# A change to a kernel

A Trainium2 kernel in Tile. Each change is traced through the code before it is run; then its result is given, and at the end why.

## The inputs

From the reference program:

~~~python
D_MODEL = 1024
BATCH = 1
SEQ = 512
DEPTH = 1
CTX_LEN = 256
GRID_W = 64
CHUNK = 64
EPS = 1e-6
A_HEADS = 8
A_DK = 128
A_DV = 128
A_CONV = 3
B_HEADS = 8
B_DK = 128
B_DV = 128
P_HEADS = 8
P_NKEYS = 128
P_EXPERTS = P_NKEYS * P_NKEYS
P_TOPK = 16
P_DQ = 128
P_BLOCK = 128
A_QKV = A_HEADS * (2 * A_DK + A_DV)
A_GATE = A_HEADS * A_DV
A_AB = 4 * A_HEADS
B_QK = B_HEADS * B_DK
B_V = B_HEADS * B_DV
MERGE_G = 2 * D_MODEL
SPLIT_IDX = (A_QKV,
             A_QKV + A_GATE,
             A_QKV + A_GATE + A_AB,
             A_QKV + A_GATE + A_AB + B_QK,
             A_QKV + A_GATE + A_AB + 3 * B_QK,
             A_QKV + A_GATE + A_AB + 3 * B_QK + B_V,
             A_QKV + A_GATE + A_AB + 3 * B_QK + 2 * B_V)
N_IN = A_QKV + A_GATE + A_AB + 3 * B_QK + 2 * B_V + MERGE_G
kernel_name = 'hybrid_gdn_hgrn2_peer_prefix_dit'
~~~

The reference program's inputs, by name, type and shape:

~~~text
x: float32 [1, 512, 1024]
c: float32 [1, 1024]
ctx: float32 [1, 256, 1024]
c_ctx: float32 [1024]
w_ada: float32 [1, 1024, 6144]
b_ada: float32 [1, 6144]
norm1_w: float32 [1, 1024]
w_in: float32 [1, 1024, 11296]
conv_w: float32 [1, 3, 3072]
a_log: float32 [1, 2, 8]
dt_bias: float32 [1, 2, 8]
gdn_norm_w: float32 [1, 128]
lb_logits: float32 [2, 1024]
hg_norm_w: float32 [1, 128]
w_pa: float32 [1, 1024, 1024]
w_pb: float32 [1, 1024, 1024]
w_o: float32 [1, 1024, 1024]
norm2_w: float32 [1, 1024]
w_query: float32 [1, 1024, 2048]
sub_keys: float32 [1, 8, 2, 128, 128]
expert_u: float32 [1, 16384, 1024]
expert_v: float32 [1, 16384, 1024]
final_norm_w: float32 [1024]
~~~

## The kernel

This version passes the check below. Parts that the changes do not touch are left out, as marked.

~~~python
import math
from itertools import chain
from contextlib import ExitStack
import concourse.bass as bass
import concourse.tile as tile
from concourse import mybir
from concourse.bass import IndirectOffsetOnAxis
F32 = mybir.dt.float32
F32R = mybir.dt.float32r
BF = mybir.dt.bfloat16
F16 = mybir.dt.float16
I32 = mybir.dt.int32
U32 = mybir.dt.uint32
AF = mybir.ActivationFunctionType
OP = mybir.AluOpType
AX = mybir.AxisListType.X
PSUM = bass.MemoryType.PSUM
DRAM = bass.MemoryType.DRAM
EPS = 1e-6
NL = 512
NCX = 256
NT = NL + NCX
D = 1024
KD = 8
NH = 8
NSEL = 128
NEG = -3.0e38
GSC = 32768.0
SEGS = ((0, 1, 16), (1, 2, 8), (2, 4, 8), (4, 8, 4), (8, 16, 1))
NCAND = sum((a1 - a0) * nb for a0, a1, nb in SEGS)
GT = 16
EG = 8
LA = 12
LD = 4
NS = 64
NR = 7
U0 = 7
UW = 23
GR = 0.9
UP = 3
UV = 16
UE = 2
TL = 2
GE = 1.0
F0 = 18
FH = 22
FL = 35
WS = 14
WF = 37
NFB = 10
SPB = 1
KB = 1
# ... lines 53 to 56 left out
CVB = 2
E2B = 1
def program(nc, tc, A, out, dbg=None):
    V, S, G, T, Y = nc.vector, nc.scalar, nc.gpsimd, nc.tensor, nc.sync
    top = ExitStack()
    const = top.enter_context(tc.tile_pool(name="const", bufs=1))
    rings = []
    RB = [RB0]
    RW = [RW0]
    dram = top.enter_context(tc.tile_pool(name="dram", bufs=1, space=DRAM))
    def show(name, ap):
        if dbg is not None:
            dbg(name, ap)
    def cst(shape, name, dt=F32):
        return const.tile(shape, dt, name=name)
    def bc(ap, n):
        return ap[:, :, None].to_broadcast([ap.shape[0], ap.shape[1], n])
    def bm(ap, n):
        return ap[:, None, :].to_broadcast([ap.shape[0], n, ap.shape[1]])
    def bcast_dram(src, n, off=0):
        return bass.AP(tensor=src.tensor, offset=src.offset + off, ap=[[0, 128], [1, n]])
    def wload(src, shape, eng=None, pool=None, bufs=None):
        raw = rings[-1].tile(shape, F32, name="wraw", bufs=RW[0])
        Y.dma_start(raw, src)
        bufs = bufs or RB[0]
        lo = (pool or rings[-1]).tile(shape, F32R, name="wlo", bufs=bufs)
        hi = (pool or rings[-1]).tile(shape, F32R, name="whi", bufs=bufs)
        S.copy(hi, raw)
        (eng or V).tensor_tensor(lo, raw, hi.bitcast(F32), op=OP.subtract)
        return hi, lo
    def mm3(o, Lh, Ll, Rh, Rl, first, last):
        T.matmul(o, Lh, Rh, start=first, stop=False)
        T.matmul(o, Lh, Rl, start=False, stop=False)
        T.matmul(o, Ll, Rh, start=False, stop=last)
    p12 = ExitStack()
    hp = p12.enter_context(tc.tile_pool(name="hp", bufs=1))
    rings.append(p12.enter_context(tc.tile_pool(name="ring", bufs=1)))
    def hct(shape, name, dt=F32):
        return hp.tile(shape, dt, name=name)
    ident = cst([128, 128], "ident")
    tri_f = hct([128, 128], "tri_f", F32R)
    tri_b = hct([128, 128], "tri_b", F32R)
    suf_f = hct([128, 128], "suf_f", F32R)
    suf_b = hct([128, 128], "suf_b", F32R)
    half1 = hct([128, 2, 128], "half1")
    ones1 = cst([128, 1], "ones1")
    m_st = [hct([128, 64], f"m_st{d}") for d in range(2)]
    m_in = [hct([128, 64], f"m_in{d}") for d in range(2)]
    m_in2 = hct([128, 2, 64], "m_in2")
    lvl2 = [hct([128, 2, 64], f"lvl2_{s}") for s in range(2)]
    dm4 = hct([128, 4, 16], "dm4")
    mk1 = hct([128, 16, 16], "mk1")
    i16 = hct([128, 16, 16], "i16")
    mhalf = cst([128, 16], "mhalf")
    V.memset(mhalf, -0.5)
# ... lines 112 to 116 left out
    tmp_ = tmpx.enter_context(tc.tile_pool(name="tmpc", bufs=1, side="right"))
    jp = tmp_.tile([128, 128], I32, name="jp")
    G.iota(jp, pattern=[[1, 128]], base=0, channel_multiplier=-1)
    V.tensor_scalar(ident, jp, 0.0, None, op0=OP.is_equal)
    j64 = tmp_.tile([128, 64], I32, name="j64")
    jl = tmp_.tile([128, 64], I32, name="jl")
    pl = tmp_.tile([128, 64], I32, name="pl")
    for h in range(2):
        s = slice(64 * h, 64 * h + 64)
        G.iota(j64[s], pattern=[[1, 64]], base=0, channel_multiplier=-1)
        G.iota(jl[s], pattern=[[1, 64]], base=0, channel_multiplier=0)
        G.iota(pl[s], pattern=[[0, 64]], base=0, channel_multiplier=1)
    V.tensor_scalar(m_st[0], j64, 0.0, None, op0=OP.is_lt)
    V.tensor_scalar(m_st[1], j64, 0.0, None, op0=OP.is_gt)
    V.tensor_scalar(m_in[0], j64, 0.0, None, op0=OP.is_ge)
    V.tensor_scalar(m_in[1], j64, 0.0, None, op0=OP.is_le)
    xr = tmp_.tile([128, 64], I32, name="xr")
    xf = tmp_.tile([128, 64], F32, name="xf")
    xg = tmp_.tile([128, 64], F32, name="xg")
    V.tensor_tensor(xr, jl, pl, op=OP.bitwise_xor)
# ... lines 137 to 145 left out
    r16 = tmp_.tile([128, 16, 16], I32, name="r16")
    o16 = tmp_.tile([128, 8, 2, 16], I32, name="o16")
    G.iota(r16, pattern=[[1, 16], [-1, 16]], base=0, channel_multiplier=0)
    G.iota(o16, pattern=[[0, 8], [1, 2], [0, 16]], base=0, channel_multiplier=0)
    V.tensor_scalar(i16, r16, 0.0, None, op0=OP.is_equal)
    V.tensor_scalar(mk1, r16, 1.0, None, op0=OP.is_equal)
    V.tensor_tensor(mk1, mk1, o16.rearrange("p a b c -> p (a b) c"), op=OP.mult)
    for h in range(2):
        s = slice(64 * h, 64 * h + 64)
        o = slice(64 - 64 * h, 128 - 64 * h)
        for t, m in ((tri_f, m_in[0]), (tri_b, m_in[1]), (suf_f, m_st[0]), (suf_b, m_st[1])):
            V.tensor_copy(t[s, s], m[s])
# ... lines 158 to 162 left out
    for nm, shp in (("cc", [128, KD, 2]), ("b_ada_c", [128, 48]), ("n1w", [128, KD]),
                    ("conv", [128, 24, 3]), ("gnw", [128, 1]), ("hnw", [128, 1])):
        small[nm] = cst(shp, nm)
        Y.dma_start(small[nm], A[nm])
    dtb = hct([128, 16], "dtb")
    Y.dma_start(dtb, bcast_dram(A["dtb"], 16))
    nA = hct([128, 16], "nA")
    Y.dma_start(nA, bcast_dram(A["alog"], 16))
    S.activation(nA, nA, AF.Exp)
    V.tensor_scalar(nA, nA, -1.0, None, op0=OP.mult)
    def rsqrt(dst, src, scale=1.0, eps=EPS):
        V.tensor_scalar(dst, src, scale, eps, op0=OP.mult, op1=OP.add)
        n = 1
        for x in dst.shape[1:]:
            n *= x
        G.tensor_tensor(dst, dst, mhalf[:dst.shape[0], :n], op=OP.pow)
    oaD = dram.tile([NH, 128, NL], F32, name="oaD")
    obD = dram.tile([NH, 128, NL], F32, name="obD")
    silc = hct([128, KD, 2], "silc")
    S.activation(silc, small["cc"], AF.Silu)
    sc1 = hct([128, 2, KD], "sc1")
    sh1 = hct([128, 2, KD], "sh1")
    ps = p12.enter_context(tc.tile_pool(name="ps", bufs=1, space=PSUM))
    hTx = ExitStack()
    phT = hTx.enter_context(tc.tile_pool(name="phT", bufs=1))
    hTh = phT.tile([128, KD, NT], F32R, name="hTh")
    hTl = phT.tile([128, KD, NT], F32R, name="hTl")
    def bank(shape, name):
        return ps.tile(shape, F32, name=name, tag="a", bufs=3)
    def quad():
        return ps.tile([128, 4, 128], F32, name="quad", tag="s", bufs=2)
    def pj(shape, name):
        return ps.tile(shape, F32, name=name, tag="pj", bufs=3)
    def proj(g, ctx):
        hi, lo = wload(A["w_c"][g], [128, KD, 128])
        r = [pj([128, NL], "pcl"), pj([128, NCX], "pcx") if ctx else None]
        for p, sl in zip(r, (slice(0, NL), slice(NL, NT))):
            if p is not None:
                for k in range(KD):
                    mm3(p, hi[:, k], lo[:, k], hTh[:, k, sl], hTl[:, k, sl], k == 0, k == KD - 1)
                    if k % 2:
                        yield
        return r
    def mixed(*gens):
        g = [[x[0], 0, x[1], True, len(x) > 2] for x in gens]
        while any(x[3] and not x[4] for x in g):
            x = min((x for x in g if x[3]), key=lambda x: (x[1] + 1) / x[2])
            x[1] += 1
            x[3] = next(x[0], x) is not x
            yield
    def weave(*gens):
        for _ in mixed(*gens):
            pass
    pgx = ExitStack()
    pg = pgx.enter_context(tc.tile_pool(name="pg", bufs=1))
    wab = pg.tile([128, KD, 32], F32, name="wab")
    wabh = pg.tile([128, KD, 128], F32R, name="wabh")
    wabl = pg.tile([128, KD, 128], F32R, name="wabl")
    for w in (wabh, wabl):
        G.tensor_scalar(w[:, :, 32:], bm(ident[:, 32:], KD), 0.0, None, op0=OP.mult)
    with tc.tile_pool(name="p0", bufs=1) as p0:
        ss = p0.tile([128, 6], F32, name="ss")
        rs = p0.tile([128, 6], F32, name="rs")
        xts = []
        for b in range(6):
            xt = p0.tile([128, D], F32, name="xt", bufs=6)
            Y.dma_start(xt, A["x_scan"][b * 128:(b + 1) * 128] if b < 4 else A["ctx"][(b - 4) * 128:(b - 3) * 128])
            scr = p0.tile([128, D], F32, name="scr")
            S.activation(scr, xt, AF.Square, accum_out=ss[:, b:b + 1])
            xts.append(xt)
        rsqrt(rs, ss, 1.0 / D)
        for b in range(6):
            V.tensor_scalar(xts[b], xts[b], rs[:, b:b + 1], None, op0=OP.mult)
        pad = [pj([128, NL], "pad") for _ in range(3)]
        part = [p0.tile([128, NL], F32, name=f"part{z}") for z in range(2)]
        for k in range(KD):
            w = p0.tile([128, 4, NL], F32, name="wada", bufs=5)
# ... lines 240 to 250 left out
        ar = p0.tile([2, 3, NL], F32, name="ar")
# ... lines 252 to 264 left out
        for k in range(KD):
            for z, bs in ((0, (0, 1, 2, 3)), (1, (4, 5))):
# ... lines 267 to 271 left out
                hf = p0.tile([128, NL], F32, name="hf", bufs=4)
# ... lines 273 to 277 left out
    def nat(ap):
        return ap.rearrange("p (c r) -> p r c", r=8)
# ... lines 280 to 285 left out
    def turned(t, p, steps, b0, n, x):
        sd, sb, sx = steps
        u = t[p:p + 64]
        return bass.AP(tensor=u.tensor, offset=u.offset + sd + (b0 + n - 1) * sb,
                       ap=[list(u.ap[0]), [-sd, 2], [-sb, n], [sx, x]])
    def slot(i, ctx):
        j = i // 2
        return (0, 4 + j if ctx else j) if i % 2 == 0 else (1, 5 - j if ctx else 3 - j)
    rowsD = dram.tile([16, NT], F32, name="rowsD")
    rowsE = dram.tile([16, 2, 6, 64], F32, name="rowsE")
    with pgx:
# ... lines 297 to 300 left out
        abT = pg.tile([32, NT], F32, name="abT")
# ... lines 302 to 306 left out
        ab = pg.tile([128, 6, 32], F32, name="ab")
        V.tensor_copy(ab, pt)
        show("ab", ab)
        z = pg.tile([128, 6, 16], F32, name="z")
        V.tensor_tensor(z, ab[:, :, 0:16], bm(dtb, 6), op=OP.add)
        e = pg.tile([128, 6, 16], F32, name="e")
        V.tensor_scalar(e, z, -1.0, None, op0=OP.mult)
        V.tensor_tensor(e, e, z, op=OP.min)
        S.activation(e, e, AF.Exp)
        w_ = pg.tile([128, 6, 16], F32, name="w_")
        V.tensor_scalar(w_, e, 2.0, None, op0=OP.add)
        V.reciprocal(w_, w_)
        V.tensor_mul(w_, w_, e)
        w2 = pg.tile([128, 6, 16], F32, name="w2")
        V.tensor_mul(w2, w_, w_)
        q = pg.tile([128, 6, 16], F32, name="q_")
# ... lines 323 to 325 left out
        V.scalar_tensor_tensor(q, q, 1.0, w_, op0=OP.add, op1=OP.mult)
        V.tensor_scalar(q, q, 2.0, None, op0=OP.mult)
        V.scalar_tensor_tensor(q, z, 0.0, q, op0=OP.max, op1=OP.add)
        g = pg.tile([128, 6, 16], F32, name="g")
        V.tensor_tensor(g, q, bm(nA, 6), op=OP.mult)
# ... lines 331 to 346 left out
        for d in range(2):
            pr = [quad(), quad()]
            rw = pg.tile([8, NT], F32, name="rw", bufs=2)
# ... lines 350 to 362 left out
    def blk(c, ctx):
        return (4 if ctx else 0) + c // 2, slice(64 * (c % 2), 64 * (c % 2) + 64), c % 2
    fillx = ExitStack()
    pf = fillx.enter_context(tc.tile_pool(name="pf", bufs=1, side="right"))
    spF = dram.tile([NH, 128, 2, NT], F32, name="spF")
    spV = dram.tile([NH, 128, NT], F32, name="spV")
    spQ = dram.tile([NH, 128, NL], F32, name="spQ")
    spG = dram.tile([NH, 128, NL], F32, name="spG")
    spM = dram.tile([16, 128, NL], F32, name="spM")
    spilled = []
    def spill(g, ctx, func, dst):
        pl, px = yield from proj(g, ctx)
        t = pf.tile([128, NT], F32, name="sp", bufs=SPB)
        S.activation(t[:, :NL], pl, func)
        if ctx:
            S.activation(t[:, NL:], px, func)
        S.dma_start(dst, t if ctx else t[:, :NL])
        spilled.append(g)
        yield
    fill = []
    for h in range(NH):
        fill += [spill(40 + 8 * d + h, True, AF.Copy, spF[h, :, d]) for d in range(2)]
        fill += [spill(56 + h, True, AF.Copy, spV[h]), spill(32 + h, False, AF.Silu, spQ[h]),
                 spill(64 + h, False, AF.Silu, spG[h])]
    fill += [spill(72 + m, False, AF.Copy, spM[m]) for m in range(16)]
    bgx = ExitStack()
    pbg = bgx.enter_context(tc.tile_pool(name="pbg", bufs=1, side="right"))
    rowD = dram.tile([4, D], F32, name="rowD")
    def ada_rows():
        cols = pbg.tile([128, 32], F32, name="cols")
        for q_ in range(4):
            for i in range(2):
                o = (2 + q_) * D + 512 * i
                acc = pbg.tile([128, 512], F32, name="bacc", bufs=1)
                for k in range(KD):
                    w = pbg.tile([128, 512], F32, name="bw", bufs=2)
# ... lines 399 to 404 left out
                    yield
                p = bank([128, 4], "pbg")
                for m in range(4):
                    T.matmul(p[:, m:m + 1], acc[:, m * 128:(m + 1) * 128], ones1, start=True, stop=True)
                V.tensor_tensor(cols[:, 8 * q_ + 4 * i:8 * q_ + 4 * i + 4], p,
                                small["b_ada_c"][:, 16 + 8 * q_ + 4 * i:20 + 8 * q_ + 4 * i], op=OP.add)
                yield
        p = bank([32, 128], "pbt")
        T.transpose(p, cols, ident)
        rows = pbg.tile([32, 128], F32, name="rows")
# ... lines 415 to 417 left out
    with tc.tile_pool(name="pA", bufs=1) as pA:
        gap = pA.tile([128, NT + 3], F32, name="gap")
# ... lines 420 to 422 left out
        prob = pA.tile([112, 16, 16], F32, name="prob")
        V.memset(prob, 0.0)
        WG = NT + 1
        TB = pA.tile([128, 2, 6, 128], F32, name="TB")
        G.memset(TB, 0.0)
        def diag(t, z):
            return t[64 * z:64 * z + 64, ..., 64 * z:64 * z + 64]
        H = [{} for _ in range(NH)]
        def col(b):
            return b * 128 + (1 if b >= 4 else 0)
        def head(t, h):
            return t.rearrange("p b (d h) -> p d b h", d=2)[:, :, :, h]
        def at(ap, o, *dims):
            return bass.AP(tensor=ap.tensor, offset=ap.offset + o, ap=[list(ap.ap[0])] + [list(x) for x in dims])
        def conv(dst, ci, ctx, turn=False):
            pl, px = yield from proj(ci, ctx)
            cw = small["conv"][:, ci]
            w = WG if ctx else NL
            S.copy(gap[:, 1:NL + 1].rearrange("p (r c) -> p r c", r=8), nat(pl))
            if ctx:
                S.copy(gap[:, NL + 2:NT + 2], px)
            cv = pA.tile([128, WG], F32, name="cv", bufs=CVB)
            S.activation(cv[:, :w], gap[:, 1:1 + w], AF.Copy, scale=cw[:, 1:2])
# ... lines 446 to 460 left out
        def norms(src, n):
            pn = bank([128, 8], "pn")
            sq = pA.tile([128, WG], F32, name="sq", tag="cv", bufs=CVB)
            S.activation(sq[:, :src.shape[1]], src, AF.Square)
            for b in range(n):
                T.matmul(pn[:, b:b + 1], sq[:, col(b):col(b) + 128], ones1, start=True, stop=True)
            r = pA.tile([128, n], F32, name=f"rn{n}", bufs=2)
            rsqrt(r, pn[:, :n])
            return r
        def ksl(kt, c, ctx):
            o = (NL + 1 if ctx else 0) + 64 * c
            return kt[:, o:o + 64]
        KT = [None] * NH
        GA = [None] * NH
        scanned = [0]
        def keys(h):
            KT[h] = pA.tile([128, WG], F32, name="kt", bufs=3)
            yield from conv(KT[h], 8 + h, True)
        def prepare(h):
            if h == 0:
                yield from keys(0)
            kt = KT[h]
            show(f"k{h}", kt)
            E_ = pA.tile([128, 2, 6, 64], F32, name="E_")
            for s_ in range(2):
# ... lines 486 to 489 left out
            S.activation(E_, E_, AF.Abs)
            S.activation(E_, E_, AF.Exp, scale=-1.0)
            yield
            rnk = bm(norms(kt, 6), 2)
            yield
            gl_ = bank([128, 6, 64], "gl_")
            for c in range(12):
                b, s, _ = blk(c % 8, c >= 8)
                T.matmul(gl_[s, b], ksl(kt, c % 8, c >= 8), ksl(kt, c % 8, c >= 8), start=True, stop=True)
            br = pA.tile([128, 3, 2, 6], F32, name="br", bufs=2)
            V.tensor_tensor(br[:, 0], head(beta, h), rnk, op=OP.mult)
            V.scalar_tensor_tensor(br[:, 1], br[:, 0], -1.0, rnk, op0=OP.mult, op1=OP.mult)
            V.scalar_tensor_tensor(br[:, 2], head(eg, h), -1.0, rnk, op0=OP.mult, op1=OP.mult)
            brS = pA.tile([128, 2, 6], F32, name="brS", bufs=2)
            V.tensor_copy(brS[0:64], br[0:64, 2])
            for b0, n in ((0, 4), (4, 2)):
                V.tensor_copy(brS[64:128, :, b0:b0 + n, None], turned(br[:, 2], 64, (6, 1, 0), b0, n, 1))
            qk = pA.tile([128, 2, 4, 64], F32, name="qk", bufs=2)
            G.tensor_tensor(qk, E_[:, :, :4], m_in2[:, :, None, :].to_broadcast([128, 2, 4, 64]), op=OP.mult)
            G.tensor_tensor(E_, E_, br[:, 1, :, :, None].to_broadcast([128, 2, 6, 64]), op=OP.mult)
            V.tensor_tensor(E_, E_, gl_[:, None].to_broadcast([128, 2, 6, 64]), op=OP.mult)
            C_ = pA.tile([128, 12, 4, 16], F32, name="C_", tag="L", bufs=3)
            Ev = E_.rearrange("p d b (q c) -> p (d b) q c", q=4)
            G.tensor_tensor(C_, Ev, dm4[:, None].to_broadcast([128, 12, 4, 16]), op=OP.mult)
            D16 = pA.tile([128, 2, 6, 16], F32, name="D16")
            V.reduce_sum(D16.rearrange("p d b c -> p (d b) c"), C_.rearrange("p a q c -> p a c q"), axis=AX)
            dd = dram.tile([2, 6, 128, 16], F32, name="dd", bufs=2)
            Y.dma_start(dd.rearrange("d b p c -> p d b c"), D16)
            Y.dma_start(prob[0:48], dd[0].rearrange("b (z r) c -> (b z) r c", r=16))
            praw = pA.tile([112, 16, 16], F32, name="praw")
# ... lines 520 to 522 left out
            XX = pA.tile([112, 2, 16, 16], F32, name="XX")
            X = XX[:, 0]
            V.tensor_tensor(X, prob, mk1[0:112], op=OP.mult)
            V.tensor_tensor(X, X, i16[0:112], op=OP.add)
            for s in (2, 4, 8):
                n = 8 // s
                t_ = pA.tile([112, 512], F32, name="t_")
                w_ = pA.tile([112, 64], F32, name="w_")
                tb = [t_[:, i * s ** 3:(i + 1) * s ** 3].rearrange("p (r c k) -> p r c k", r=s, c=s)
                      for i in range(n)]
                for i in range(n):
                    o = 34 * s * i
                    V.tensor_tensor(tb[i], at(prob, o + 16 * s, (16, s), (0, s), (1, s)),
                                    at(X, o, (0, s), (1, s), (16, s)), op=OP.mult)
                V.reduce_sum(w_[:, :n * s * s], t_[:, :n * s ** 3].rearrange("p (a k) -> p a k", k=s), axis=AX)
                for i in range(n):
                    o = 34 * s * i
                    V.tensor_tensor(tb[i], at(X, o + 17 * s, (16, s), (0, s), (1, s)),
                                    at(w_, s * s * i, (0, s), (1, s), (s, s)), op=OP.mult)
                    V.reduce_sum(at(X, o + 16 * s, (16, s), (1, s)), tb[i], axis=AX)
            S.copy(XX[:, 1], X.rearrange("p r c -> p c r"))
            XD = dram.tile([2, 2, 48, 256], F32, name="XD", bufs=2)
            Xv = XX.rearrange("p w r c -> p w (r c)")
# ... lines 546 to 549 left out
            qn = pA.tile([128, NL], F32, name="qn", bufs=1)
            yield from conv(qn, h, False)
            rnq = norms(qn, 4)
            gq_ = bank([128, 4, 64], "gq_")
            for c in range(8):
                b, s, _ = blk(c, False)
                T.matmul(gq_[s, b], ksl(kt, c, False), qn[:, c * 64:c * 64 + 64], start=True, stop=True)
            V.tensor_tensor(qk, qk, gq_[:, None].to_broadcast([128, 2, 4, 64]), op=OP.mult)
            yield
            vT = pA.tile([128, WG], F32, name="vT")
            yield from conv(vT, 16 + h, True, turn=True)
            ktm = pA.tile([128, 6, 128], F32, name="ktm", bufs=2)
            vtm = pA.tile([128, 6, 128], F32, name="vtm", bufs=2)
            for src, dst in ((kt, ktm), (vT, vtm)):
                for b0, b1 in ((4, 6), (0, 4)):
                    pk = bank([128, 4, 128], "pk")
                    for b in range(b0, b1):
                        T.transpose(pk[:, b - b0], src[:, col(b):col(b) + 128], ident)
                    S.copy(dst[:, b0:b1], pk[:, :b1 - b0])
                    yield
            yield from mixed((levels(h, E_, XD, br), 10), (ahead(h), 14))
            H[h] = (kt, qn, rnq, brS, qk, ktm, vtm, GA[h])
            yield
        def ahead(h):
            if h + 1 < NH:
                yield from keys(h + 1)
            pl, _ = yield from proj(24 + h, False)
            GA[h] = pA.tile([128, NL], F32, name="ga", bufs=2)
            S.activation(GA[h].rearrange("p (r c) -> p r c", r=8), nat(pl), AF.Silu)
            yield
        def levels(h, E_, XD, br):
            TT = []
            for w in range(2):
                t16 = pA.tile([128, 2, 6, 16], F32, name="t16", bufs=2)
# ... lines 584 to 586 left out
                full = pA.tile([128, 2, 6, 64], F32, name=f"T{w}", tag=f"T{w}", bufs=1)
                G.tensor_tensor(full.rearrange("p d b (q c) -> p (d b) q c", q=4),
                                t16.rearrange("p d b c -> p (d b) c")[:, :, None, :].to_broadcast([128, 12, 4, 16]),
                                dm4[:, None].to_broadcast([128, 12, 4, 16]), op=OP.mult)
                TT.append(full)
            Ti, Tt = TT
            for s_ in range(2):
                L = pA.tile([128, 2, 6, 64], F32, name="L", tag="L", bufs=3)
                G.tensor_tensor(L, E_, lvl2[s_][:, :, None, :].to_broadcast([128, 2, 6, 64]), op=OP.mult)
                for d in range(2):
                    w1 = bank([128, 6, 64], "w1")
                    for b in range(6):
                        for z in range(2):
                            s = slice(64 * z, 64 * z + 64)
                            T.matmul(w1[s, b], L[s, d, b], Tt[s, d, b], start=True, stop=True)
                    ws = pA.tile([128, 6, 64], F32, name="ws", bufs=2)
                    S.copy(ws, w1)
                    yield
                    z1 = bank([128, 6, 64], "z1")
                    for b in range(6):
                        for z in range(2):
                            s = slice(64 * z, 64 * z + 64)
                            T.matmul(z1[s, b], Ti[s, d, b], ws[s, b], start=True, stop=True)
                    if s_ == 0:
                        z2 = bank([128, 6, 64], "z2")
                        for b in range(6):
                            for z in range(2):
                                s = slice(64 * z, 64 * z + 64)
                                T.matmul(z2[s, b], ws[s, b], Ti[s, d, b], start=True, stop=True)
                        V.tensor_tensor(Ti[:, d], Ti[:, d], z2, op=OP.add)
# ... lines 617 to 625 left out
        def scan(h):
            kt, qn, rnq, brS, qk, ktm, vtm, ga = H[h]
            qd = pA.tile([128, 2, NL], F32, name="qd")
            Y.dma_start(qd, bass.AP(tensor=rowsD.tensor, offset=rowsD.offset + h * NT,
                                    ap=[[0, 128], [8 * NT, 2], [1, NL]]))
            S.activation(qd, qd, AF.Exp)
            G.tensor_tensor(qd, qd, bm(qn, 2), op=OP.mult)
            Sx = [pA.tile([128, 8, 128], F32, name="Sx", bufs=2) for d in range(2)]
            vn = pA.tile([128, 2, 4, 128], F32, name="vn")
            prev = [None, None]
            pair = [quad(), quad()]
            for st in range(12):
# ... lines 638 to 642 left out
                C = []
                for d in range(2):
                    c = order[d][0 if ctx else 1][i]
                    b, s, hf = blk(c, ctx)
                    C.append((b, s, hf))
                    if prev[d] is not None:
                        T.matmul(here[s, 0], ksl(kt, c, ctx), prev[d], start=True, stop=True)
                if prev[0] is None:
                    tmp = vtm[:, sb]
                else:
                    tmp = pA.tile([128, 128], F32, name="tmp", bufs=3)
# ... lines 654 to 656 left out
                if more:
                    vd = pA.tile([128, 128], F32, name="vd", bufs=3)
                    V.tensor_scalar(vd, here[:, 1], edS[:, sd, sb, h:h + 1], None, op0=OP.mult)
                if not ctx:
                    S.copy(vn[:, sd, sb], here[:, 1])
                if more:
                    po_ = [here[:, 2], other[:, 3]]
                    for d, (b, s, hf) in enumerate(C):
                        T.matmul(po_[d], ktm[s, b], vd[s], start=True, stop=True)
                    for d, (b, s, hf) in enumerate(C):
                        lt = order[d][1]
                        if ctx and i < 3:
                            nxt = pA.tile([128, 128], F32, name="sc_", bufs=4)
# ... lines 670 to 679 left out
            scanned[0] += 1
            po = quad()
            turns = [(2 * b + z, d) for b in range(4) for d in range(2) for z in range(2)]
            for c, d in turns:
                b, s, _ = blk(c, False)
                T.matmul(po[s, b], qd[:, d, 64 * c:64 * c + 64], Sx[d][:, c], start=(c < 2 and d == 0), stop=False,
                         skip_group_check=True)
            for c, d in turns:
                b, s, _ = blk(c, False)
                T.matmul(po[s, b], qk[s, d, b], vn[(s, *slot(7 - c if d else c, False))],
                         start=False, stop=(c > 5 and d == 1), skip_group_check=True)
            yield
            finish(nc, pA, quad, rsqrt, po, rnq, 128 ** -0.5, ident, small["gnw"], ga, oaD[h], False, bc)
            yield
        rows_ = ada_rows()
# ... lines 695 to 702 left out
    with tc.tile_pool(name="pB", bufs=1) as pB:
        cmask = pB.tile([128, 12, 64], F32, name="cmask")
# ... lines 705 to 707 left out
        lbl = pB.tile([128, 2, NH], F32, name="lbl")
        Y.dma_start(lbl, A["lbc"])
        lb = pB.tile([128, NH], F32, name="lb")
        om = pB.tile([128, NH], F32, name="om")
        V.tensor_tensor(om, lbl[:, 0], lbl[:, 1], op=OP.max)
        V.tensor_tensor(lbl, lbl, bm(om, 2), op=OP.subtract)
        S.activation(lbl, lbl, AF.Exp)
        V.tensor_tensor(om, lbl[:, 0], lbl[:, 1], op=OP.add)
# ... lines 716 to 718 left out
        m_bd = [pB.tile([128, 128], F32, name=f"m_bd{d}") for d in range(2)]
        for d in range(2):
            for z in range(2):
                V.tensor_tensor(m_bd[d][:, 64 * z:64 * z + 64], m_in[d], half1[:, z, 0:64], op=OP.mult)
        kz = [pB.tile([128, NL], F32, name=f"kz{d}") for d in range(2)]
        for d in range(2):
            G.memset(kz[d], 0.0)
        K = [None] * NH
        def rev(t):
            return bass.AP(tensor=t.tensor, offset=t.offset + NT - 1, ap=[list(t.ap[0]), [-1, NT]])
        def lat(t):
            return t[:, :, :NL].rearrange("p d (c x) -> p d c x", x=64)
        def prepare_b(h):
            while len(spilled) < 5 * h + 5:
                next(fill)
            kt = pB.tile([128, 2, NT], F32, name="kt_b", bufs=KB)
            Y.dma_start(kt, spF[h])
            S.activation(kt, kt, AF.Sigmoid)
            V.tensor_scalar(kt, kt, om[:, h:h + 1], lb[:, h:h + 1], op0=OP.mult, op1=OP.add)
            LF = pB.tile([128, 2, NT], F32, name="LF", tag="x", bufs=2)
            S.activation(LF, kt, AF.Ln)
            G.tensor_scalar(kt, kt, -1.0, 1.0, op0=OP.mult, op1=OP.add)
            yield
            bcs = pB.tile([128, 2, NT], F32, name="bcs", bufs=KB)
# ... lines 743 to 745 left out
            def pick(o, step, n, rep):
                return bass.AP(tensor=bcs.tensor, offset=bcs.offset + o,
                               ap=[pp, [step, 2], [64, n]] + ([[0, rep]] if rep else []))
            et = pB.tile([128, 2, 12], F32, name="et", bufs=2)
            S.activation(et, pick(63, NT - 63, 12, 0), AF.Exp)
            kd = pB.tile([128, 2, NT], F32, name="kd", tag="x", bufs=2)
            V.tensor_tensor(kd.rearrange("p d (c x) -> p d c x", x=64), pick(63, NT - 63, 12, 64),
                            bcs.rearrange("p d (c x) -> p d c x", x=64), op=OP.subtract)
            S.activation(kd, kd, AF.Exp)
            G.tensor_tensor(kd, kd, kt, op=OP.mult)
            yield
            vT = pB.tile([128, NT], F32, name="vT_b")
            Y.dma_start(vT, spV[h])
            vt = pB.tile([128, 6, 128], F32, name="vt_b", bufs=2)
            kdt = pB.tile([128, 12, 128], F32, name="kdt", bufs=2)
            q = pB.tile([128, NL], F32, name="q_b")
            Y.dma_start(q, spQ[h])
            E1 = pB.tile([128, 2, NL], F32, name="E1", bufs=2)
            E2 = pB.tile([128, 2, NL], F32, name="E2", bufs=E2B)
            E3 = pB.tile([128, 2, NL], F32, name="E3", bufs=2)
            V.tensor_tensor(lat(E1), lat(bcs), pick(32, NT - 1, 8, 64), op=OP.subtract)
            S.activation(E2, E1, AF.Exp, scale=-1.0)
            S.activation(E1, E1, AF.Exp)
            S.activation(E3, bcs[:, :, :NL], AF.Exp)
            yield
            V.tensor_tensor(E2, E2, kt[:, :, :NL], op=OP.mult)
            V.tensor_tensor(E1, E1, bm(q, 2), op=OP.mult)
            G.tensor_tensor(E3, E3, bm(q, 2), op=OP.mult)
            src = [(vT, vt)] + [(kd[:, d], kdt[:, 6 * d:6 * d + 6]) for d in range(2)]
            for s_, t_ in src:
                for b0, b1 in ((0, 4), (4, 6)):
                    pk = bank([128, 4, 128], "pkb")
                    for b in range(b0, b1):
                        T.transpose(pk[:, b - b0], s_[:, b * 128:(b + 1) * 128], ident)
                    S.copy(t_[:, b0:b1], pk[:, :b1 - b0])
                yield
            K[h] = (vt, kdt, et, E1, E2, E3)
            yield
        def scan_b(h):
            vt, kdt, et, E1, E2, E3 = K[h]
            scs, Sxs = [], []
            for d in range(2):
                kv_ = slice(32 * d, 32 * d + 32)
                S.copy(kz[d].rearrange("p (c x) -> p c x", x=64)[:, :, kv_], lat(E2)[:, d, :, kv_])
                pq = bank([128, 4, 2, 64], "pq")
                for b in range(4):
                    o = b * 128
                    Eq = E1[:, d, o:o + 128].rearrange("p (z x) -> p z x", z=2)
                    for q0, kk_ in ((32 * d, kz[d]), (32 - 32 * d, E2[:, d])):
                        T.matmul(pq[:, b, :, q0:q0 + 32], kk_[:, o:o + 128], Eq[:, :, q0:q0 + 32],
                                 start=True, stop=True)
                sc_ = pB.tile([128, 4, 128], F32, name="sc_b", bufs=3)
                V.tensor_tensor(sc_, pq.rearrange("p b z x -> p b (z x)"), bm(m_bd[d], 4), op=OP.mult)
                scs.append(sc_)
                Sxs.append(pB.tile([128, 8, 128], F32, name="Sx_b", bufs=3))
                yield
            G.tensor_tensor(scs[0], scs[0], scs[1], op=OP.add)
            prev = [None, None]
            for s0, s1 in ((0, 4), (4, 8), (8, 11)):
                pu = [quad(), quad()]
                cs = []
                for st in range(s0, s1):
                    ctx = st < 4
                    for d in range(2):
                        c = order[d][0][st] if ctx else order[d][1][st - 4]
                        b, s, hf = blk(c, ctx)
                        cs.append((st, d, c, ctx, hf))
                        T.matmul(pu[hf][:, st - s0], kdt[s, 6 * d + b], vt[s, b], start=True, stop=True)
                yield
                for st, d, c, ctx, hf in cs:
                    i = st if ctx else st - 4
                    lt = order[d][1]
                    if ctx and i < 3:
                        nxt = pB.tile([128, 128], F32, name="sd_", bufs=4)
                    else:
                        nxt = Sxs[d][:, lt[0] if ctx else lt[i + 1]]
                    if prev[d] is None:
                        S.copy(nxt, pu[hf][:, st - s0])
                    else:
                        j = (8 if ctx else 0) + c
                        V.scalar_tensor_tensor(nxt, prev[d], et[:, d, j:j + 1], pu[hf][:, st - s0],
                                               op0=OP.mult, op1=OP.add)
                    prev[d] = nxt
                    if d:
                        yield
            gb = pB.tile([128, NL], F32, name="gb")
            Y.dma_start(gb, spG[h])
            po = bank([128, 4, 128], "po")
            for b in range(4):
                T.matmul(po[:, b], scs[0][:, b], vt[:, b], start=True, stop=False)
                for z in range(2):
                    c = 2 * b + z
                    for d in range(2):
                        T.matmul(po[64 * z:64 * z + 64, b], E3[:, d, c * 64:c * 64 + 64], Sxs[d][:, c],
                                 start=False, stop=(d == 1))
            yield
            finish(nc, pB, lambda: bank([128, 4, 128], "pt_f"), rsqrt, po, None, 128 ** -0.5, ident, small["hnw"], gb, obD[h], True, bc)
            yield
        weave((prepare_b(0), 8), (fill, 8, True))
# ... lines 845 to 851 left out
    pm = pmx.enter_context(tc.tile_pool(name="pm", bufs=1, side="right"))
    mTh = pm.tile([128, KD, NL], F32R, name="mTh")
    mTl = pm.tile([128, KD, NL], F32R, name="mTl")
    wox = ExitStack()
    pW = wox.enter_context(tc.tile_pool(name="pW", bufs=1, side="right"))
    def wo_half(n, pool):
        return [wload(A["w_o"][n, kp], [128, 2, 512], pool=pool, bufs=4) for kp in range(4)]
    with tc.tile_pool(name="pM", bufs=1) as pM:
        mTf = pM.tile([128, KD, NL], F32, name="mTf")
        for z, (nm, src, w) in enumerate((("a", oaD, "w_pa"), ("b", obD, "w_pb"))):
            ol = pM.tile([128, KD, NL], F32R, name="ol", bufs=2)
            oh = pM.tile([128, KD, NL], F32R, name="oh", bufs=2)
            for k in range(KD):
                of = pM.tile([128, NL], F32, name="of", bufs=2)
                Y.dma_start(of, src[k])
                S.copy(oh[:, k], of)
                (G if k % 3 == 2 else V).tensor_tensor(ol[:, k], of, oh[:, k].bitcast(F32), op=OP.subtract)
            show("o" + nm, oh)
            if z == 1:
                Wo = [wo_half(0, pW)]
            for g in range(4):
                sg = []
                for j in range(2):
                    t = pM.tile([128, NL], F32, name="sg", bufs=4)
                    r = pM.tile([128, NL], F32, name="sgr", bufs=1)
                    Y.dma_start(r, spM[8 * z + 2 * g + j])
                    S.activation(t.rearrange("p (r c) -> p r c", r=8), nat(r), AF.Sigmoid)
                    sg.append(t)
                pw = [bank([128, NL], "pp_") for _ in range(2)]
                for kh in range(2):
                    hi, lo = wload(A[w][g, kh], [128, 4, 256])
                    for j in range(2):
                        c = slice(j * 128, j * 128 + 128)
                        for k in range(4):
                            kk = 4 * kh + k
                            mm3(pw[j], hi[:, k, c], lo[:, k, c], oh[:, kk], ol[:, kk], kk == 0, kk == KD - 1)
                for j in range(2):
# ... lines 889 to 892 left out
                    else:
                        V.tensor_mul(sg[j], sg[j], p)
                        V.tensor_add(mTf[:, m], mTf[:, m], sg[j])
                        S.copy(mTh[:, m], mTf[:, m])
                        V.tensor_sub(mTl[:, m], mTf[:, m], mTh[:, m].bitcast(F32))
    p12.close()
    RB[0] = RB2
    RW[0] = RW2
    rings.append(top.enter_context(tc.tile_pool(name="ring2", bufs=1)))
    show("mT", mTh)
    NG = 128
    ND = NL - NG
    NTG = ND // GT
    x1D = dram.tile([4, 128, D], F32, name="x1D")
    GD = dram.tile([128, NTG, 128, GT], F32, name="GD")
    pt_ = top.enter_context(tc.tile_pool(name="ptT", bufs=1))
    tTh = pt_.tile([128, KD, NL], F32R, name="tTh")
    tTl = pt_.tile([128, KD, NL], F32R, name="tTl")
    ttk = pt_.tile([128, D], F32, name="ttk")
    afD = dram.tile([NS, 128, ND], F32, name="afD")
    afs = {}
    kept = [None]
    psU = top.enter_context(tc.tile_pool(name="psU", bufs=2, space=PSUM))
    def side_u(e):
        Uh, Ul = wload(A["u_t"][e], [128, KD, 128], eng=G if e < NS + LA and (e % UP or e < UV) else V)
        p = psU.tile([128, ND], F32, name="pS")
        for k in range(KD):
            mm3(p, Uh[:, k], Ul[:, k], tTh[:, k, NG:], tTl[:, k, NG:], k == 0, k == KD - 1)
        if e < NS:
            af = pt_.tile([128, ND], F32, name="afx", bufs=2)
            S.activation(af, p, AF.Gelu)
            S.dma_start(afD[e], af)
        else:
            afs[e] = kept[0].tile([128, ND], F32, name="af", bufs=LA + 1)
            S.activation(afs[e], p, AF.Gelu)
    with tc.tile_pool(name="pN", bufs=1) as pN, tc.tile_pool(name="ps2", bufs=1, space=PSUM) as ps2:
        g1b = pN.tile([128, D], F32, name="g1b")
        s2b = pN.tile([128, D], F32, name="s2b")
        w2b = pN.tile([128, D], F32, name="w2b")
        n2b = pN.tile([128, D], F32, name="n2b", tag="x1", bufs=3)
        Wo.append(wo_half(1, pN))
        for q_, t in enumerate((g1b, s2b, w2b)):
            Y.dma_start(t, bcast_dram(rowD, D, q_ * D))
        Y.dma_start(n2b, bcast_dram(A["n2row"], D))
        V.scalar_tensor_tensor(w2b, w2b, 1.0, n2b, op0=OP.add, op1=OP.mult)
        ss = pN.tile([128, 4], F32, name="ss2")
        rs = pN.tile([128, 4], F32, name="rs2")
        X1 = [None] * 4
        def outp(b, n):
            if n == 0:
                X1[b] = pN.tile([128, D], F32, name="x1", bufs=3)
                Y.dma_start(X1[b], A["x"][b * 128:(b + 1) * 128])
            t = slice(b * 128, b * 128 + 128)
            p = ps2.tile([128, NL], F32, name="po2", tag="c", bufs=4)
            for k in range(KD):
                hi, lo = Wo[n][k // 2]
                mm3(p, mTh[:, k, t], mTl[:, k, t], hi[:, k % 2], lo[:, k % 2], k == 0, k == KD - 1)
            ns = slice(n * 512, n * 512 + 512)
            tm = pN.tile([128, NL], F32, name="tm", bufs=1)
            V.tensor_mul(tm, p, g1b[:, ns])
            V.tensor_add(X1[b][:, ns], X1[b][:, ns], tm)
        def norm2(b):
# ... lines 955 to 957 left out
            tt = ttk if b == 0 else pN.tile([128, D], F32, name="tt", bufs=2)
            S.activation(tt, x1, AF.Square, accum_out=ss[:, b:b + 1])
            rsqrt(rs[:, b:b + 1], ss[:, b:b + 1], 1.0 / D)
            for k in (0, 4):
# ... lines 962 to 964 left out
                pt2 = ps2.tile([128, 4, 128], F32, name="ptt", tag="b", bufs=2)
# ... lines 966 to 978 left out
    rt = top.enter_context(tc.tile_pool(name="rt", bufs=1))
    gates = [rt.tile([128, NH, 16], F32, name=f"gate{b}") for b in range(4)]
    eidx = rt.tile([128, NSEL], I32, name="eidx")
    with tc.tile_pool(name="pE", bufs=1) as pE, tc.tile_pool(name="ps4", bufs=1, space=PSUM) as ps4:
        nacc = [0]
        def accbank(shape, name, i=None):
            if i is None:
                i = nacc[0] % 6
                nacc[0] += 1
            return ps4.tile(shape, F32, name=name, tag=f"acc{i}", bufs=1)
        kept[0] = pE
        gs = pE.tile([128, NSEL], F32, name="gs")
        ga_ = pE.tile([128, NSEL], F32, name="gact")
        gacc = pE.tile([128, D], F32, name="gacc")
        scr = pE.tile([128, D], BF, name="gscr")
        def row(name):
            return pE.tile([128, D], F32, name=name, tag="gr", bufs=NR)
        held = [None]
        ng = [0]
        def paced(i):
            if held[0] is not None:
                tc.add_manual_dep(i.ins, held[0].ins.name,
                                  mybir.DependencyInfo(mybir.DependencyClass.NoSync, mybir.DependencyReason.DATA),
                                  reason="paced gathers")
# ... lines 1003 to 1017 left out
        def gathers(lim):
            while ng[0] < min(lim, 2 * NSEL):
                gather(ng[0])
                ng[0] += 1
        with tc.tile_pool(name="pR", bufs=1, side="right") as pR:
            io2 = pR.tile([128, 128, 2], F16, name="io2")
            G.iota(io2, pattern=[[1, 128], [0, 2]], base=0, channel_multiplier=0, allow_small_or_imprecise_dtypes=True)
            tv = [pR.tile([128, 16, 16], F32, name=f"tv{b}") for b in range(4)]
            ti = [pR.tile([128, 16, 16], U32, name=f"ti{b}") for b in range(4)]
            for g in range(8):
# ... lines 1028 to 1035 left out
                sk = pR.tile([128, 2, 128], F32, name="sk", bufs=2)
                Y.dma_start(sk, A["skT"][:, 2 * g:2 * g + 2])
                for j in range(2):
                    hc = 2 * g + j
                    qT_ = pR.tile([128, NL], F32, name="qT_", bufs=2)
# ... lines 1041 to 1044 left out
                    for b in range(4):
                        v, ix = tv[b][:, hc], ti[b][:, hc]
                        s2 = pR.tile([128, 128], F32, name="s2", bufs=2)
# ... lines 1048 to 1052 left out
            def routing(b):
                tf = pR.tile([128, 16, 16, 2], F16, name="tf", bufs=1)
# ... lines 1055 to 1057 left out
                cand = pR.tile([128, NH, NCAND], F32, name="cand", bufs=2)
# ... lines 1059 to 1065 left out
                top_s = pR.tile([128, NH, 16], F32, name="top_s", bufs=2)
                pos = pR.tile([128, NH, 16], U32, name="pos", bufs=2)
                for h in range(NH):
                    c2 = pR.tile([128, NCAND], F32, name="c2", bufs=2)
# ... lines 1070 to 1076 left out
                p3 = pR.tile([128, 128], U32, name="p3")
                p2 = pR.tile([128, 128], U32, name="p2")
                V.tensor_single_scalar(p3, pf, 3, op=OP.logical_shift_right)
                V.tensor_single_scalar(p2, pf, 2, op=OP.logical_shift_right)
                fa = pR.tile([128, 128], F32, name="fa", bufs=2)
                fb = pR.tile([128, 128], F32, name="fb", bufs=2)
                fs_ = pR.tile([128, 128], F32, name="fs_")
# ... lines 1084 to 1091 left out
                f16 = [pR.tile([128, 64, 2], F16, name=f"f16_{i}") for i in range(2)]
# ... lines 1093 to 1096 left out
                ef = pR.tile([128, 2, 128], F32, name="ef", bufs=2)
                for i in range(2):
                    eq = pR.tile([128, 64, 16, 2], F16, name="eq", tag="oh", bufs=4)
# ... lines 1100 to 1111 left out
                sm = pR.tile([128, NH, 1], F32, name="sm", bufs=2)
# ... lines 1113 to 1122 left out
                sel = pR.tile([128, 16, 2, 8], F16, name="sel", bufs=2)
                ghl = pR.tile([128, 2, 128], F16, name="ghl", bufs=2)
# ... lines 1125 to 1127 left out
                def over(ap):
                    n = ap.shape[1] // 2
                    return ap.rearrange("p (t u) -> p t u", u=2)[:, :, None, :].to_broadcast([128, n, 128, 2])
                for tg in range(128 // GT):
                    st = pR.tile([128, 128, GT], F32, name="gst", bufs=2)
                    for t8 in range(0, GT, 8):
                        ts = slice(tg * GT + t8, tg * GT + t8 + 8)
                        oh1 = pR.tile([128, 8, 128, 2], F16, name="oh1", tag="oh", bufs=4)
                        oh2 = pR.tile([128, 8, 128, 2], F16, name="oh2", tag="oh", bufs=4)
# ... lines 1137 to 1154 left out
            def us():
                for e in range(UE, NS + LA):
                    side_u(e)
                    if started[0]:
                        started[0] += 1
                        gathers(int((started[0] - 1) * GR))
                    yield
# ... lines 1162 to 1169 left out
        pX = tc.tile_pool(name="pX", bufs=1, side="right")
        with pX as pX:
# ... lines 1172 to 1175 left out
            def gates_in(e, j):
                if j == 0:
                    grs[e] = pX.tile([128, NTG, EG, GT], F32, name="gread", bufs=2)
                t = slice(j * NTG // EG, (j + 1) * NTG // EG)
                Y.dma_start(grs[e][:, t], GD[:, t, e:e + EG, :])
            for i in range(128):
# ... lines 1182 to 1184 left out
                if 128 - NS <= i + LD < 128:
                    n = (e + LD) % 128
                    afs[n] = pE.tile([128, ND], F32, name="af", bufs=LA + 1)
# ... lines 1188 to 1196 left out
                ag = pE.tile([128, ND], F32, name="ag", bufs=2)
                G.tensor_tensor(ag.rearrange("p (g t) -> p g t", t=GT), af.rearrange("p (g t) -> p g t", t=GT),
                                gr[:, :, e % EG, :], op=OP.mult)
                ah = pE.tile([128, ND], F32R, name="ah", bufs=2)
                al = pE.tile([128, ND], F32R, name="al", bufs=2)
# ... lines 1202 to 1218 left out
            fnb = pX.tile([128, D], F32, name="fnb")
            Y.dma_start(fnb, bcast_dram(A["fnw"], D))
            g2b = pX.tile([128, D], F32, name="g2b")
            Y.dma_start(g2b, bcast_dram(rowD, D, 3 * D))
            fs = pX.tile([128, 4, 2], F32, name="fs")
            fr = pX.tile([128, 4], F32, name="fr")
# ... lines 1225 to 1239 left out
def finish(nc, pool, quad, rsqrt, po, rq, scale, ident, nw, gate, dst, permute, bc):
    V, S, T = nc.vector, nc.scalar, nc.tensor
    ssq = pool.tile([128, 4], F32, name="ssq", bufs=2)
    s = pool.tile([128, 4], F32, name="s_fin", bufs=2)
    for b in range(4):
        scr = pool.tile([128, 128], F32, name="scr_f", bufs=2)
        S.activation(scr, po[:, b], AF.Square, accum_out=ssq[:, b:b + 1])
    if rq is not None:
        V.tensor_scalar(s, rq, scale, None, op0=OP.mult)
# ... lines 1249 to 1254 left out
        V.tensor_scalar(s, s, scale, None, op0=OP.mult)
    on = pool.tile([128, 4, 128], F32, name="on", tag="on", bufs=1)
    V.tensor_tensor(on, po, bc(s, 128), op=OP.mult)
# ... lines 1258 to 1260 left out
    oT = pool.tile([128, NL], F32, name="oT", tag="on", bufs=1)
# ... lines 1262 to 1266 left out
        V.scalar_tensor_tensor(oT, src, nw, gate, op0=OP.mult, op1=OP.mult)
# ... lines 1268 to 1307 left out
def kernel(**inputs):
# ... lines 1309 to 1313 left out
    A = {k: nc.dram_tensor("in_" + k, v.shape, mybir.dt.from_np(v.dtype), kind="ExternalInput").ap()
         for k, v in arrays.items()}
    out = nc.dram_tensor("out_0_dram", (NL, D), F32, kind="ExternalOutput").ap()
# ... lines 1317 to 1321 left out
~~~

## The check

Each version is built for the chip and then run in the instruction-level simulator with its race detector on. The run must end, and the outputs must be finite and agree with the reference within bounds. A version can fail by a data race, a semaphore race, a deadlock, NaN or inf, wrong values, a read of memory that it has not written, or a refusal by the build. The simulator fills memory that was never written with NaN and refuses most reads of bytes that still belong to an earlier tile. Tile gives a tile its slot at its first write; tiles of one tag take their slots in the order in which the code first writes them, while other ready work may be reordered; a deadlock over slots is found when the kernel is built.

## Change 1, to the kernel above

~~~diff
--- before.py
+++ after.py
@@ -102,6 +102,7 @@
     ones1 = cst([128, 1], "ones1")
     m_st = [hct([128, 64], f"m_st{d}") for d in range(2)]
     m_in = [hct([128, 64], f"m_in{d}") for d in range(2)]
+    d64 = hct([128, 64], "d64")
     m_in2 = hct([128, 2, 64], "m_in2")
     lvl2 = [hct([128, 2, 64], f"lvl2_{s}") for s in range(2)]
     dm4 = hct([128, 4, 16], "dm4")
@@ -128,6 +129,7 @@
         G.iota(pl[s], pattern=[[0, 64]], base=0, channel_multiplier=1)
     V.tensor_scalar(m_st[0], j64, 0.0, None, op0=OP.is_lt)
     V.tensor_scalar(m_st[1], j64, 0.0, None, op0=OP.is_gt)
+    V.tensor_scalar(d64, j64, 0.0, None, op0=OP.is_equal)
     V.tensor_scalar(m_in[0], j64, 0.0, None, op0=OP.is_ge)
     V.tensor_scalar(m_in[1], j64, 0.0, None, op0=OP.is_le)
     xr = tmp_.tile([128, 64], I32, name="xr")
@@ -490,12 +492,16 @@
             S.activation(E_, E_, AF.Abs)
             S.activation(E_, E_, AF.Exp, scale=-1.0)
             yield
-            rnk = bm(norms(kt, 6), 2)
-            yield
             gl_ = bank([128, 6, 64], "gl_")
             for c in range(12):
                 b, s, _ = blk(c % 8, c >= 8)
                 T.matmul(gl_[s, b], ksl(kt, c % 8, c >= 8), ksl(kt, c % 8, c >= 8), start=True, stop=True)
+            gd = pA.tile([128, 6, 64], F32, name="gd")
+            V.tensor_tensor(gd, gl_, bm(d64, 6), op=OP.mult)
+            rnk = pA.tile([128, 6], F32, name="rnk", bufs=2)
+            V.reduce_sum(rnk, gd, axis=AX)
+            rsqrt(rnk, rnk)
+            rnk = bm(rnk, 2)
             br = pA.tile([128, 3, 2, 6], F32, name="br", bufs=2)
             V.tensor_tensor(br[:, 0], head(beta, h), rnk, op=OP.mult)
             V.scalar_tensor_tensor(br[:, 1], br[:, 0], -1.0, rnk, op0=OP.mult, op1=OP.mult)
@@ -720,9 +726,12 @@
         for d in range(2):
             for z in range(2):
                 V.tensor_tensor(m_bd[d][:, 64 * z:64 * z + 64], m_in[d], half1[:, z, 0:64], op=OP.mult)
-        kz = [pB.tile([128, NL], F32, name=f"kz{d}") for d in range(2)]
+        m_i = [pB.tile([128, 4, 128], I32, name=f"m_i{d}") for d in range(2)]
+        scz = [[pB.tile([128, 4, 128], F32, name=f"scz{d}{j}") for j in range(2)] for d in range(2)]
         for d in range(2):
-            G.memset(kz[d], 0.0)
+            V.tensor_copy(m_i[d], bm(m_bd[d], 4))
+            for j in range(2):
+                G.memset(scz[d][j], 0.0)
         K = [None] * NH
         def rev(t):
             return bass.AP(tensor=t.tensor, offset=t.offset + NT - 1, ap=[list(t.ap[0]), [-1, NT]])
@@ -783,23 +792,17 @@
             yield
         def scan_b(h):
             vt, kdt, et, E1, E2, E3 = K[h]
-            scs, Sxs = [], []
+            Sxs = []
             for d in range(2):
-                kv_ = slice(32 * d, 32 * d + 32)
-                S.copy(kz[d].rearrange("p (c x) -> p c x", x=64)[:, :, kv_], lat(E2)[:, d, :, kv_])
-                pq = bank([128, 4, 2, 64], "pq")
+                pq = bank([128, 4, 128], "pq")
                 for b in range(4):
                     o = b * 128
-                    Eq = E1[:, d, o:o + 128].rearrange("p (z x) -> p z x", z=2)
-                    for q0, kk_ in ((32 * d, kz[d]), (32 - 32 * d, E2[:, d])):
-                        T.matmul(pq[:, b, :, q0:q0 + 32], kk_[:, o:o + 128], Eq[:, :, q0:q0 + 32],
-                                 start=True, stop=True)
-                sc_ = pB.tile([128, 4, 128], F32, name="sc_b", bufs=3)
-                V.tensor_tensor(sc_, pq.rearrange("p b z x -> p b (z x)"), bm(m_bd[d], 4), op=OP.mult)
-                scs.append(sc_)
+                    T.matmul(pq[:, b], E2[:, d, o:o + 128], E1[:, d, o:o + 128], start=True, stop=True)
+                V.copy_predicated(scz[d][h % 2], m_i[d], pq)
                 Sxs.append(pB.tile([128, 8, 128], F32, name="Sx_b", bufs=3))
                 yield
-            G.tensor_tensor(scs[0], scs[0], scs[1], op=OP.add)
+            sc_ = pB.tile([128, 4, 128], F32, name="sc_b", bufs=2)
+            G.tensor_tensor(sc_, scz[0][h % 2], scz[1][h % 2], op=OP.add)
             prev = [None, None]
             for s0, s1 in ((0, 4), (4, 8), (8, 11)):
                 pu = [quad(), quad()]
@@ -832,7 +835,7 @@
             Y.dma_start(gb, spG[h])
             po = bank([128, 4, 128], "po")
             for b in range(4):
-                T.matmul(po[:, b], scs[0][:, b], vt[:, b], start=True, stop=False)
+                T.matmul(po[:, b], sc_[:, b], vt[:, b], start=True, stop=False)
                 for z in range(2):
                     c = 2 * b + z
                     for d in range(2):
~~~

### Trace

1. The diff, hunk by hunk.
- Hunk 1: new tile `d64` [128, 64] F32 in pool `hp`.
- Hunk 2: VectorE writes `d64` as `j64 == 0`.
- Hunk 3: `norms(kt, 6)` and one `yield` go; new `gd` [128, 6, 64] and `rnk` [128, 6] in `pA`; `gl_` (PSUM tag "a") gets an extra VectorE reader.
- Hunk 4: `kz` goes; new `m_i` (2 tiles, I32) and `scz` (4 tiles, F32, zeroed by GpSimd), each [128, 4, 128] in `pB`.
- Hunk 5: `pq` becomes [128, 4, 128] with one matmul E2 × E1 per b; `copy_predicated` into `scz[d][h % 2]`; `sc_b` goes from bufs=3 to bufs=2 and holds the sum.
- Hunk 6: the `po` matmul reads `sc_`.

2. Does `d64` pick the diagonal? `G.iota(j64[s], pattern=[[1, 64]], base=0, channel_multiplier=-1)` is issued per half of 64 partitions. The tiles `tri_f[s, s]` are built from `m_in[0][s]` for both halves, which only gives a triangle if `j64` is column minus local partition. So `is_equal` 0 marks column = local partition in each half. It is written after both iotas and long before `prepare`.

3. Is the new `rnk` the same quantity? Old: `pn[:, b]` = sum over features of `sq[:, col(b):col(b)+128]`, partition p = token col(b)+p. New: `gl_[s, b]` = Gram matrix of `ksl(kt, c % 8, c >= 8)`.
- c=0: b=0, partitions 0:64, columns 0:64.
- c=5: b=2, partitions 64:128, columns 320:384 = col(2)+64.
- c=8: ctx, b=4, offset 513 = col(4).
- c=11: c%8=3, b=5, partitions 64:128, offset 513+192=705 = col(5)+64 = 641+64.
All 12 blocks are written, so `gd` reads no unwritten PSUM. The diagonal is |k|², `reduce_sum` over the last axis gives [128, 6], and the mapping agrees with the old one.

4. Operands in hunk 3. `V.tensor_tensor(gd, gl_, bm(d64, 6))` has one PSUM input. `rsqrt(rnk, rnk)` runs `V.tensor_scalar` in place on SBUF, then GpSimd `pow` with `mhalf[:128, :6]`, SBUF only. Both readers of `gl_` are VectorE, and Tile tracks the read after the matmuls. The removed `norms` call held one tag "a" slot (`pn`) and one "cv" slot (`sq`); its removal lowers slot demand. The removed `yield` changes only the interleaving; `gl_` is written and fully read with no `yield` between, as before.

5. Space. `d64` 256 bytes per partition; `gd` 6·64·4 = 1536 bytes; `rnk` two small slots, while `rn6` goes. In `pB`: plus `m_i` 2·2048 = 4096, plus `scz` 4·2048 = 8192, minus `kz` 2·2048 = 4096, minus one `sc_b` slot 2048: net +6144 bytes. The totals depend on RB0, RW0 and left-out tiles and cannot be formed, so overflow stays a possibility. `pq` is 512 fp32, one bank.

6. `copy_predicated(scz[d][h % 2], m_i[d], pq)`. Output and mask are SBUF from partition 0; the data is the single PSUM input. The mask is I32, made by `V.tensor_copy(m_i[d], bm(m_bd[d], 4))` from 0.0/1.0 values. Positions outside the mask keep the zero from `G.memset`, for h=0, 1, and again h=2 through 7, since the mask is fixed. The overwrite at h=2 follows the GpSimd add of h=0 through Tile's tracking of the same tile. `sc_` lives from the add to the four `po` matmuls of the same head; two slots suffice for one live tile per `scan_b`. The driver lines 845 to 851 are left out.

7. Are masked values equal to the old ones? d=0: mask `m_in[0]` keeps query column ≥ key partition within a chunk. Old: queries 0:32 used `kz[0]` (keys 0:32 of each chunk, rest zero); queries 32:64 used all of E2. For queries 0:32 the mask keeps only keys ≤ query, all within 0:32, so the kept entries agree. d=1 mirrors this: queries 32:64 keep keys ≥ query, within 32:64. The kept values match.

8. What did `kz` remove? `E1 = exp(bcs − ref)`, `E2 = exp(−(bcs − ref))·kt`, with ref from `pick(32, NT - 1, 8, 64)`, the chunk's middle element. `bcs` is taken to be the cumulative sum of `LF = Ln(f)` per chunk; its lines 743 to 745 are left out, but `et = exp(pick(63, ...))` uses it as a chunk decay. For d=0, with `bcs` decreasing along the chunk: query position 0 has E1 = exp(+A), A = sum of |ln f| over 32 steps; key position 63 has E2 = exp(+B), B over 31 steps. The old code never multiplied these: queries 0:32 met zeroed keys 32:64. The new matmul forms exp(A+B)·q·k in `pq`. The remaining old products paired a large factor with a small one, or across chunks one large with at most one large of the lower... test in the next step.

9. Resolving that. Old q0=0 (E1 large) met keys 0:32 of both chunks, where E2 ≤ 1. Old q0=32 (E1 ≤ 1) met all keys. So no old product had two large factors, which is why a plain multiply by the mask was safe. The new matmul has two large factors in a quarter of each block, within and across chunks.

10. Does it overflow? fp32 overflows at exp(88.7). The passing code needs A, B < 88.7 each, else E1 or E2 is already inf. The new product overflows where A+B > 88.7 less ln|q·k|, a mean |ln f| above about 1.4 over 63 steps. f = lb + om·sigmoid(x), with lb from a two-way softmax of `lbc`, finished in lines 716 to 718, left out. With lb near 0.5, |ln f| ≤ 0.69 and A+B ≤ 44: no overflow. With lb near 0 and x of unit scale, the mean |ln sigmoid| is about 0.8, A+B near 51, and overflow needs an unlucky channel out of 2048; a larger spread of x makes it likely. The input draw is not given. The `kz` split and the switch from multiply to predicated copy both suggest the author expects inf there.

11. If inf forms, does it travel? It would sit in `pq` at unmasked-out positions only; `copy_predicated` does not copy them, so `scz`, `sc_` and the output stay finite. Opposite-signed infs sum to NaN in PSUM, also uncopied. Whether the simulator rejects a non-finite matmul result or a non-finite operand read by `copy_predicated` is not stated; the Trainium skill does not say.

12. Weighing. No race, slot cycle or unwritten read was found, and kept values agree. Possible faults in order met: build refusal for 6144 more bytes in `pB` or for the new instruction form; then inf in `pq`, needing both overflow and a check on intermediates. Neither is certain. The riskiest new access is `copy_predicated` reading `pq`, closed for the output by the mask `m_i[d]` and `G.memset(scz[d][j], 0.0)`. A two-entry softmax bound near 0.5 would keep the products finite. The forecast is a pass, with NaN or inf on the way as the main alternative.

Verdict before the run: it passes the check (chance of passing: 60 in 100).

### Result

The version produced NaN or inf.

~~~text
NonfiniteError: pq_8150 has 2 nonfinite elements, 0.0030517578125%
~~~

## Trying a fix

Steps 8 to 10 found it, and the run settles step 11's doubt: two nonfinite scores in `pq_8150`, 2 of 128·512 = 0.0030517578125%, suffice. Masking follows the overflow. The zeroed `kz` keys must return before the matmul; single `scz` buffers free their 4096 bytes.

~~~diff
--- before.py
+++ after.py
@@ -728,9 +728,10 @@
                 V.tensor_tensor(m_bd[d][:, 64 * z:64 * z + 64], m_in[d], half1[:, z, 0:64], op=OP.mult)
         m_i = [pB.tile([128, 4, 128], I32, name=f"m_i{d}") for d in range(2)]
-        scz = [[pB.tile([128, 4, 128], F32, name=f"scz{d}{j}") for j in range(2)] for d in range(2)]
+        scz = [pB.tile([128, 4, 128], F32, name=f"scz{d}") for d in range(2)]
+        kz = [pB.tile([128, NL], F32, name=f"kz{d}") for d in range(2)]
         for d in range(2):
             V.tensor_copy(m_i[d], bm(m_bd[d], 4))
-            for j in range(2):
-                G.memset(scz[d][j], 0.0)
+            G.memset(scz[d], 0.0)
+            G.memset(kz[d], 0.0)
         K = [None] * NH
         def rev(t):
@@ -795,13 +796,18 @@
             Sxs = []
             for d in range(2):
-                pq = bank([128, 4, 128], "pq")
+                kv_ = slice(32 * d, 32 * d + 32)
+                S.copy(kz[d].rearrange("p (c x) -> p c x", x=64)[:, :, kv_], lat(E2)[:, d, :, kv_])
+                pq = bank([128, 4, 2, 64], "pq")
                 for b in range(4):
                     o = b * 128
-                    T.matmul(pq[:, b], E2[:, d, o:o + 128], E1[:, d, o:o + 128], start=True, stop=True)
-                V.copy_predicated(scz[d][h % 2], m_i[d], pq)
+                    Eq = E1[:, d, o:o + 128].rearrange("p (z x) -> p z x", z=2)
+                    for q0, kk_ in ((32 * d, kz[d]), (32 - 32 * d, E2[:, d])):
+                        T.matmul(pq[:, b, :, q0:q0 + 32], kk_[:, o:o + 128], Eq[:, :, q0:q0 + 32],
+                                 start=True, stop=True)
+                V.copy_predicated(scz[d], m_i[d], pq.rearrange("p b z x -> p b (z x)"))
                 Sxs.append(pB.tile([128, 8, 128], F32, name="Sx_b", bufs=3))
                 yield
             sc_ = pB.tile([128, 4, 128], F32, name="sc_b", bufs=2)
-            G.tensor_tensor(sc_, scz[0][h % 2], scz[1][h % 2], op=OP.add)
+            G.tensor_tensor(sc_, scz[0], scz[1], op=OP.add)
             prev = [None, None]
             for s0, s1 in ((0, 4), (4, 8), (8, 11)):
~~~

The large query factors again meet only zeroed large keys, so every element of `pq` is written and finite as in the passing kernel. Two `kz` tiles replace two `scz` tiles, so `pB` keeps its size. The next head's predicated copy waits for the previous add on the same tile. What remains open is a fault in `copy_predicated` or a later consumer hidden behind this one; a pass is much likelier. Chance of passing: 88 in 100.

The patched version passed the check.

The run confirms that separating the large factors ahead of the matmul is enough, with the predicated copy and the Gram-diagonal norm kept; nothing was run on a chip. The patch cures the fault. It gives up the second `scz` buffer per direction, so that the next head's copy must wait for the previous head's add, and takes back the removal of `kz` and the single matmul per `b`. With every element of `pq` finite again, the old multiply by the mask would serve as well as the predicated copy. Whether `pB` needed the freed 4096 bytes was not tested. Which halves hold the large factors rests on `bcs` being a running sum per chunk; lines 743 to 745, which come between its allocation and its first use, are left out.

## Why change 1 failed

The message names the PSUM tile `pq`: its two non-finite elements failed the run, although a later mask would discard them. Its percentage is of 128·512 elements, which fits the copy's read of the whole tile, not a matmul's write of [128, 128]. Before the change, `kz[d]` kept the two large factors apart, so the product was never formed. The entries that `m_i[d]` keeps were finite there, so the failing ones lie where it is 0. The output would then stay finite and only the checker objects; no chip run is shown.

The trace in hindsight. Steps 8 and 9 found the mechanism. Step 12 went wrong in resting its forecast on "A two-entry softmax bound near 0.5 would keep the products finite." The conditional is true, but that value of `lb` was assumed; `lbc` is an input whose draw is not printed, and step 10 had left overflow open. The printed code pointed the other way. The passing kernel pays a memset, a copy and twice the matmuls for `kz`, and the change swaps a mask multiply for `copy_predicated`, which leaves the masked-out scores at zero where `pq` holds a non-finite element, while a multiply by 0 would give NaN there; step 10 saw both signs, and step 12 did not weigh them.

Step 11 treated a check on intermediates as unknown, and step 12 closed the risk "for the output" only. Step 11's "unmasked-out positions" is a slip for masked-out ones. The other possible faults, 6144 more bytes in `pB` and the new instruction form, did not stop the build. The patched version keeps that size, `m_i` and `copy_predicated`, and passes.

To carry over. When a change removes zeroing that kept two large exponential factors from meeting in a matmul and masks the result afterwards, bound the sum of the two exponents against fp32's limit near 88.7. The simulator rejected the non-finite PSUM tile here although a predicated copy was to discard those elements.
